# A change to a kernel

A Trainium2 kernel in raw Bass. Each change is traced through the code before it is run; then its result is given, and at the end why.

## The inputs

From the reference program:

~~~python
D_MODEL = 1024
BATCH = 1
SEQ = 512
DEPTH = 1
GRID_W = 64
CTX_LEN = 256
EPS = 1e-6
MLA_HEADS = 8
MLA_NOPE = 64
MLA_ROPE = 32
MLA_V_HEAD = 64
MLA_Q_LORA = 384
MLA_KV_LORA = 256
MLA_WIDTH = MLA_HEADS * MLA_V_HEAD
MLA_SCALE = (MLA_NOPE + MLA_ROPE) ** -0.5
ROPE_AXIS_DIM = MLA_ROPE // 2
ROPE_THETA = 10000.0
Q_BLOCK = 128
GLA_HEADS = 4
GLA_HEAD_K = 128
GLA_HEAD_V = 128
GLA_KEY = GLA_HEADS * GLA_HEAD_K
GLA_VALUE = GLA_HEADS * GLA_HEAD_V
GLA_QSCALE = GLA_HEAD_K ** -0.5
GATE_RANK = 16
GATE_NORM = 16.0
GLA_CHUNK = 64
D_FF = 2816
CONV_W = 3
IN_SPLITS = (MLA_Q_LORA, MLA_KV_LORA, MLA_ROPE, GLA_KEY, GLA_KEY, GLA_VALUE, GLA_VALUE, 2 * GATE_RANK, 2 * D_MODEL)
IN_COLS = sum(IN_SPLITS)
DEPTH_2 = 4
N_MIXERS = 3
N_A = (DEPTH_2 + 2) // 3
N_B = (DEPTH_2 + 1) // 3
N_C = DEPTH_2 // 3
D_RNN = 1280
A_HEADS = 16
A_HEAD_DIM = D_RNN // A_HEADS
A_CONV = 4
LRU_C = 8.0
D_SGU = D_MODEL
SGU_CHUNK = 128
SGU_GROUPS = 8
SGU_GROUP_DIM = D_SGU // SGU_GROUPS
C_CONV = 3
def setup_inputs(seed=0):
    out = dict(first_inputs(seed))
    for name, value in second_inputs(seed + 1).items():
        if name != "x":
            out[name + "_2"] = value
    return out
def setup_inputs(seed=0):
    import zlib
    import numpy as np
    out = dict(_drawn_inputs(seed))
    spreads = {}
    factors = {'b_ada': 2.752,
     'norm1_g': 3.047,
     'q_norm_g': 8.0,
     'kv_norm_g': 7.597,
     'gla_b_decay': 6.361,
     'gla_norm_g': 6.332,
     'conv_b': 39.556,
     'a_gate_a_b_2': 3.757,
     'norm2_g': 7.045}
    for name, (base, spread) in spreads.items():
        noise = np.random.default_rng([zlib.crc32(name.encode()), seed]).standard_normal(out[name].shape)
        drawn = base * np.exp(spread * noise) if base else spread * noise
        out[name] = jnp.asarray(drawn.astype(out[name].dtype))
    for name, factor in factors.items():
        out[name] = (out[name] * factor).astype(out[name].dtype)
    return out
~~~

## The kernel

This version passes the check below. Parts that the changes do not touch are left out, as marked.

~~~python
from contextlib import ExitStack
import numpy as np
import concourse.bass as bass
from concourse import mybir
F32 = mybir.dt.float32
F32R = mybir.dt.float32r
ALU = mybir.AluOpType
ACT = mybir.ActivationFunctionType
AX = mybir.AxisListType
P = 128
D = 1024
KT = D // P
T = 512
C = 256
TC = T + C
# ... lines 16 to 18 left out
SLOTS = 4
BANKS = 4
TP = 8
LAYERS = 4
RT = 1280 // P
# ... lines 24 to 30 left out
def own(gate, i):
    return ("own", (gate, i), None)
# ... lines 33 to 47 left out
QL, KVL = 384 // P, 256 // P
HEADS, NOPE, ROPE = 8, 64, 32
QK = NOPE + ROPE
MLA_SCALE = float(QK) ** -0.5
GH = 4
# ... lines 53 to 58 left out
GRID_W, GRID_H = 64, T // 64
ADA_SLOTS = 4
# ... lines 61 to 66 left out
OUT_AHEAD = OUT_Q + QL
AHEAD = [("q", 0), ("r", 0), ("r", 1)]
OUT_MISC = OUT_AHEAD + len(AHEAD)
# ... lines 70 to 72 left out
OUT_KVNORM = OUT_QNORM + 1
GLA_STEPS = 2 * GH
def gla_outputs():
    at, n = {part: OUT_AHEAD + i for i, part in enumerate(AHEAD)}, OUT_KVNORM + 2
    for name, i, count in gla_order():
        at[name, i] = n
# ... lines 79 to 121 left out
class Turn:
# ... lines 123 to 126 left out
    def value(self, count, per_turn=None):
        if self.it is None:
            return count
        return self.it * (self.rate if per_turn is None else per_turn) + count
def build(nc, io, names, upto=None, start_x=False):
    n_panels = io["weights"].shape[0]
    with ExitStack() as whole:
        def sem(name):
# ... lines 135 to 140 stand in the diff
        w_raw = sb("w_raw", [P, SLOTS, TP * P])
        w_hi = sb("w_hi", [P, SLOTS, TP * P], F32R)
        w_lo = sb("w_lo", [P, SLOTS, TP * P], F32R)
        table = sb("table", [P, names["width"]])
# ... lines 145 to 147 left out
        square = norms[:, 0:2, :]
# ... lines 149 to 152 left out
        def col(name, i=0):
            return table[:, names[name] + i:names[name] + i + 1]
# ... lines 155 to 168 left out
                cnv_hi=([P, KT, T], F32R), cnv_lo=([P, KT, T], F32R))
        M = memory
        acc = whole.enter_context(nc.psum_tensor("acc", [P, BANKS, T], F32))
        stat = whole.enter_context(nc.psum_tensor("stat", [P, T], F32))
# ... lines 173 to 178 stand in the diff
        out_taken = [sem(f"out_taken{b}") for b in range(BANKS)]
        const_in = sem("const_in")
        x_in = sem("x_in")
        squared = sem("squared")
# ... lines 183 to 242 left out
            first_out["mix", layer] = n
            n += (A_OUTS, B_OUTS, C_OUTS)[layer % 3]
            first_out["mlp", layer] = n
            n += M_OUTS
# ... lines 247 to 252 stand in the diff
            return acc[:, o % BANKS, :]
        def scan_input(half, i):
            if half == 0:
                return M["rec_u"][:, i, :]
# ... lines 257 to 259 left out
        def wait_made(eng, o, turn=None):
            eng.wait_ge(out_made, turn.value(o + 1) if turn else o + 1)
        def wait_taken(eng, o, turn=None):
            v = o // BANKS + 1
            eng.wait_ge(out_taken[o % BANKS], turn.value(v, turn.rate // BANKS) if turn else v)
# ... lines 265 to 282 left out
            if part in GATE_SIDE:
                return [side[:, 0, :], side[:, 1, :], stat[:, :], side[:, 2, :]][GATE_SIDE.index(part)]
            return bank(gate_out(inst, half, part))
        def wait_gate_made(eng, inst, half, part):
            if part in GATE_SIDE:
# ... lines 288 to 293 stand in the diff
            else:
                wait_taken(eng, gate_out(inst, half, ("x", i)))
        with ExitStack() as first:
            def fb(name, shape, dt=F32):
                return first.enter_context(nc.sbuf_tensor(name, shape, dt))
# ... lines 299 to 303 left out
            rope = fb("rope", [P, T])
# ... lines 305 to 309 left out
            with nc.sbuf_tensor("ada", [P, ADA_SLOTS, D], F32) as ada:
# ... lines 311 to 313 left out
            with ExitStack() as part:
                def fa(name, shape, dt=F32):
                    return part.enter_context(nc.sbuf_tensor(name, shape, dt))
                with ExitStack() as norm_part:
                    xc = norm_part.enter_context(nc.sbuf_tensor("xc", [P, KT, C], F32))
                    with nc.sbuf_tensor("ada_n", [P, 2, D], F32) as ada_n:
                        pass
                    norm_part.enter_context(nc.sbuf_tensor("ada_n_room", [P, 2, D], F32))
                    cvec = norm_part.enter_context(nc.sbuf_tensor("cvec", [P, D], F32))
                    norm_part.enter_context(nc.sbuf_tensor("mod_room", [P, D], F32))
                    mod_rows = norm_part.enter_context(nc.sbuf_tensor("mod_rows", [P, D], F32))
                    ada_more = norm_part.enter_context(nc.sbuf_tensor("ada_more", [P, ADA_FIRST - 2 - ADA_SLOTS, D], F32))
                with nc.sbuf_tensor("low_square", [P, QL * T + KVL * TC], F32) as low_square:
                    pass
                zb = fa("zb", [P, TC])
                ln = fa("ln", [P, TC])
                b_cum = fa("b_cum", [P, TC])
                kd = fa("kd", [P, TC])
                qe = fa("qe", [P, T])
                ke = fa("ke", [P, T])
                kd_tok = fa("kd_tok", [P, KB, P])
                a_t = fa("a_t", [P, 4, P])
# ... lines 336 to 347 stand in the diff
                reset = fa("reset", [P, TC + 1])
                gq = fa("gq", [P, 2, T])
                gr = fa("gr", [P, 2, T])
                chunk_decay = fa("chunk_decay", [P, 2, NCH])
            with ExitStack() as part:
                om_hi = fa("om_hi", [P, 4, T], F32R)
                om_lo = fa("om_lo", [P, 4, T], F32R)
                with ExitStack() as att:
                    def ft(name, shape, dt=F32):
                        return att.enter_context(nc.sbuf_tensor(name, shape, dt))
                    q_t = ft("q_t", [P, HEADS, T])
                    k_t = ft("k_t", [P, HEADS, TC])
                    v_mla = ft("v_mla", [P, KB, T])
                    with nc.sbuf_tensor("kv_hi", [P, KVL, TC], F32R) as kv_hi:
# ... lines 362 to 369 left out
            main.close()
            with ExitStack() as part:
                ff_hi = fa("ff_hi", [P, 2, 8, T], F32R)
                ff_lo = fa("ff_lo", [P, 2, 8, T], F32R)
                ff_conv = fa("ff_conv", [P, 2, T])
# ... lines 375 to 381 stand in the diff
               [(x_blocks[:, 12:16, :], norm_blocks[:, 0:2, :]), (norm_blocks[:, 2:6, :], norm_blocks[:, 6:8, :])]]
        def p_block(group, head, b):
            return p_t[group % 2][head][b // 4][:, b % 4, :]
        o_norm = square_sum
        key_spread = norms[:, 3:5, :].rearrange("p n t -> p (n t)")
        q_rope = [square[:, 0, :], rstd]
        kv_lo = om_lo[:, :, :].rearrange("p k t -> p (k t)")[:, 0:KVL * TC].rearrange("p (k t) -> p k t", k=KVL)
        tail = [t[:, :, :].rearrange("p k c -> p (k c)") for t in (hc_hi, hc_lo)]
        zq_hi = [tail[0][:, 3 * T:4 * T], tail[1][:, 0:T], tail[1][:, T:2 * T]]
        zq_lo = [tail[1][:, 2 * T:3 * T], tail[1][:, 3 * T:4 * T], zq_tail[:, :]]
        ada_slot = [ada[:, s, :] for s in range(ADA_SLOTS)]
        ada_slot += [ada_more[:, s, :] for s in range(ADA_FIRST - 2 - ADA_SLOTS)] + [ada_n[:, s, :] for s in range(2)]
# ... lines 394 to 399 stand in the diff
        vec_in = sem("vec_in")
        silu_made = sem("silu_made")
        ada_sums = sem("ada_sums")
        ada_kept = sem("ada_kept")
# ... lines 404 to 427 left out
        lr_hi = sem("lr_hi")
        lr_lo = sem("lr_lo")
        rope_in = sem("rope_in")
# ... lines 431 to 472 left out
        def first_block_sp(sp, load_panel):
            def load_ada(m):
# ... lines 475 to 479 left out
                sp.dma_start(ada_slot[slot], io["ada"][m]).then_inc(ada_in[slot], 16)
            sp.dma_start(x[:, 0:KT // 2, :], io["x"][:, 0:KT // 2, :]).then_inc(x_in, 16)
# ... lines 482 to 487 left out
            sp.dma_start(xc[:, :, :], io["ctx"]).then_inc(ctx_in, 16)
            sp.dma_start(cvec[:, :], io["cvec"]).then_inc(vec_in, 16)
            for n in range(2, SLOTS):
                load_panel(sp, n, n)
            for n in range(SLOTS, 2 * SLOTS):
                sp.wait_ge(panel_made, n - SLOTS + 1)
                load_panel(sp, n % SLOTS, n)
            for i, m in enumerate(range(ADA_FIRST, 6 * KT)):
                load_ada(m)
                if i % 4 == 3:
                    n = 2 * SLOTS + i // 4
                    sp.wait_ge(panel_made, n - SLOTS + 1)
                    load_panel(sp, n % SLOTS, n)
        def first_block_pe(pe, turn, next_tile, mm, begin_out, project, tile, norm_sum, skip_to_panel):
# ... lines 502 to 528 left out
            def first_two():
                a, b = begin_out(), begin_out()
                pe.wait_ge(panel_made, 1)
                for k in range(KT + SECOND_LAG):
# ... lines 533 to 541 left out
                    if j == 0:
                        pe.wait_ge(panel_made, 2)
                    if j >= 0:
                        cols = slice(P * j, P * j + P)
                        ins = mm(b, w_hi[:, 1, cols], h_hi[:, j, :], j == 0, False)
                        if j == KT - 1:
                            ins.then_inc(panel_used, 1)
# ... lines 549 to 565 left out
            for k in range(KT):
                pe.wait_ge(squared, KT + k + 1)
                pe.matmul(stat[:, 0:C], ones[:, :], ctx_squares[:, k, :], start=(k == 0), stop=(k == KT - 1)).then_inc(summed, 1)
# ... lines 569 to 575 left out
            for k in range(KT):
                if k % 2 == 0:
                    slot, _ = next_tile()
                    tile[0] += TP - 1
                cols = slice(T * (k % 2), T * (k % 2) + T)
                for tb in range(KB):
                    hi, lo = (h_hi, h_lo) if tb < 4 else (hc_hi, hc_lo)
# ... lines 583 to 591 left out
            def token_sums(tiles, n, at):
                out = begin_out()
                for b in range(n):
                    for k in range(tiles):
                        ins = pe.matmul(out[:, P * b:P * b + P], low_square[:, at(k, b):at(k, b) + P], ones[:, :],
                                        start=(k == 0), stop=(k == tiles - 1))
                ins.then_inc(out_made, 1)
            token_sums(QL, 4, lambda k, b: T * k + P * b)
            token_sums(KVL, 4, lambda k, b: QL * T + TC * k + P * b)
            token_sums(KVL, KB - 4, lambda k, b: QL * T + TC * k + T + P * b)
            def gla_part(name, i):
                assert turn.out == OUT_GLA[name, i]
                if name == "k":
                    both(h_parts, hc_parts, T, C)
                if name in ("q", "r"):
# ... lines 607 to 619 stand in the diff
                    if i == 0:
                        pe.wait_ge(small_in, 16)
                    for b0, b1 in ((0, 4), (4, KB)):
                        out = begin_out()
                        for b in range(b0, b1):
# ... lines 625 to 656 left out
                if name == "spread":
                    pe.wait_ge(head_diag, i + 1)
                    out = begin_out()
                    pe.matmul(out[:, :], ones[:, :], square[:, i % 2, :], start=True, stop=True).then_inc(out_made, 1)
# ... lines 661 to 696 left out
            for pair in range(HEADS // 2):
                both([(kv_hi[:, k, 0:T], kv_lo[:, k, 0:T]) for k in range(KVL)],
                     [(kv_hi[:, k, T:TC], kv_lo[:, k, T:TC]) for k in range(KVL)], T, C,
                     (lambda k: pe.wait_ge(lr_lo, QL + k + 1)) if pair == 0 else None)
            slot, _ = next_tile()
# ... lines 702 to 726 left out
            def values(group, blocks):
                pair, half = group // 2, group % 2
                if blocks[0] == 0:
                    pe.wait_ge(turned_taken, GROUP * (group + 1))
                    if group == 0:
                        wait_taken(pe, OUT_V + KB - 1)
                        pe.wait_ge(gla_y, GH)
                    if half == 0 and pair >= 2:
                        pe.wait_ge(om_lo_made, pair - 1)
                for b in blocks:
                    for head in range(2):
                        rows = slice(64 * head, 64 * head + 64)
# ... lines 739 to 788 left out
        def first_block_act(act, feed):
# ... lines 790 to 793 left out
            def link(ins):
                steps[0] += 1
                ins.then_inc(act_chain, 1)
                act.wait_ge(act_chain, steps[0])
            act.dma_start(c_cols[:, :, :], io["c_cols"]).then_inc(c_in, 16)
            act.dma_start(x[:, KT // 2:, :], io["x"][:, KT // 2:, :]).then_inc(x_in, 16)
            act.dma_start(identity[:, :], io["identity"]).then_inc(small_in, 16)
            act.dma_start(rope[:, :], io["rope"]).then_inc(mix_in, 16)
# ... lines 802 to 805 left out
            def sq(k, norm, src):
# ... lines 807 to 809 left out
                act.activation(squares(norm, k), src[:, k, 0:w], ACT.Square).then_inc(squared, 1)
            def root_of(norm):
# ... lines 812 to 820 left out
                act.activation(root[:, 0:w], stat[:, 0:w], ACT.Sqrt, bias=col("eps"), scale=1.0 / D).then_inc(root_made, 1)
            def modulated(n0, src, hi):
                for k in range(KT):
                    act.wait_ge(n_scaled_made, n0 + k + 1)
                    act.activation(hi[:, k, :], src[:, k, :], ACT.Copy).then_inc(h_hi_made, 1)
# ... lines 826 to 829 left out
            act.activation(mod_rows[:, 0:T], ada_rows, ACT.Copy).then_inc(ada_kept, 1)
            act.wait_ge(rstd_made, 1)
            for k in range(KT):
                act.wait_ge(n_scaled_made, k + 1)
                act.activation(h_hi[:, k, :], x[:, k, :], ACT.Copy).then_inc(h_hi_made, 1)
# ... lines 835 to 837 left out
            def take(o, out, func=ACT.Copy, width=T, **kw):
                wait_made(act, o)
                act.activation(out, bank(o)[:, 0:width], func, **kw).then_inc(out_taken[o % BANKS], 1)
            def take_root(o, out, n, count):
                wait_made(act, o)
                act.activation(out, bank(o)[:, 0:P * n:P], ACT.Sqrt, bias=col("eps"), scale=1.0 / count).then_inc(out_taken[o % BANKS], 1)
            def gla_take(name, h):
# ... lines 845 to 855 left out
                if name == "r":
                    if h >= 2:
                        act.wait_ge(gla_y, h - 1)
                    take(o, gr[:, h % 2, :], func=ACT.Silu)
            root_of(1)
            for m in range(2):
                take(OUT_Q + m, z_q[:, m, :])
            act.wait_ge(vec_in, 16)
            act.activation(cvec[:, :], cvec[:, :], ACT.Silu).then_inc(silu_made, 1)
            modulated(KT, xc, hc_hi)
# ... lines 866 to 875 stand in the diff
            for o in [*range(OUT_Q, OUT_AHEAD), *range(OUT_KV, OUT_GV)]:
                wait_taken(act, o)
            for k in range(QL):
                act.activation(low_square[:, T * k:T * k + T], z_q[:, k, :], ACT.Square)
            for k in range(KVL):
                at = QL * T + TC * k
                ins = act.activation(low_square[:, at:at + TC], z_kv[:, k, :], ACT.Square)
            ins.then_inc(lr_sq, 1)
            for tb in range(4):
                take(OUT_GV + tb, v_tok[:, tb, :])
# ... lines 886 to 889 left out
            def gate_logs(u):
# ... lines 891 to 899 left out
                act.activation(ln[:, :], ln[:, :], ACT.Ln, bias=col("one")).then_inc(gla_ln, 1)
# ... lines 901 to 914 left out
            def head_square(h):
# ... lines 916 to 918 left out
                act.activation(square[:, h % 2, :], side[:, h % 2, :], ACT.Square).then_inc(gla_sq, 1)
# ... lines 920 to 932 left out
            def head_output_high(h):
                act.wait_ge(gla_y, h + 1)
                act.activation(og_hi[:, h, :], o_norm[:, :], ACT.Copy).then_inc(og_hi_made, 1)
# ... lines 936 to 941 left out
            for u in range(GLA_STEPS):
# ... lines 943 to 961 left out
                if u == GLA_STEPS - 3:
                    for k in range(QL):
                        act.activation(zq_hi[k], z_q[:, k, :], ACT.Copy, scale=col("q_norm", k)).then_inc(lr_hi, 1)
# ... lines 965 to 967 left out
            act.dma_start(rope_q[:, :, :], io["rope_q"]).then_inc(rope_in, 16)
# ... lines 969 to 973 left out
            for k in range(KVL):
                act.activation(kv_hi[:, k, :], z_kv[:, k, :], ACT.Copy).then_inc(lr_hi, 1)
# ... lines 976 to 979 left out
            for pair in range(HEADS // 2):
# ... lines 981 to 985 left out
                act.activation(q_t[0:64, 2 * pair + 1, :], bank(o)[64:P, :], ACT.Copy).then_inc(out_taken[o % BANKS], 1)
            for pair in range(HEADS // 2):
# ... lines 988 to 990 left out
                act.activation(k_t[0:64, 2 * pair + 1, 0:T], bank(o)[64:P, :], ACT.Copy).then_inc(out_taken[o % BANKS], 1)
# ... lines 992 to 994 left out
            def exps(u):
# ... lines 996 to 999 left out
                for i, (c0, c1) in enumerate(((0, T), (T, TC))):
                    act.activation(prob[:, u % 2, c0:c1], bank(o + i)[:, 0:c1 - c0], ACT.Exp, scale=score_scale[:, 0, qb:qb + 1],
                                   bias=att_stat[:, u % 2, 1:2], accum_out=att_stat[:, u % 2, 2 + i:3 + i])\
                       .then_inc(out_taken[(o + i) % BANKS], 1)
            def pair_high(pair):
                act.wait_ge(att_o, pair + 1)
                act.activation(om_hi[:, pair, :], side[:, pair % 2, :], ACT.Copy).then_inc(om_hi_made, 1)
            exps(0)
            for u in range(UNITS):
# ... lines 1009 to 1016 left out
                act.activation(high_blocks[:, :, cols], stat[:, 0:2 * P].rearrange("p (b q) -> p b q", b=2),
                               ACT.Copy).then_inc(turned_taken, 1)
            pair_high(HEADS // 2 - 1)
            for k in range(KT):
                act.dma_start(x[:, k, :], io["x"][:, k, :]).then_inc(x_in, 16)
# ... lines 1022 to 1024 left out
            act.activation(rec_cl[:, 1, :], rec_cl[:, 0, :], ACT.Ln, bias=col("one")).then_inc(rec_cl_ln, 1)
            for m in range(KT):
# ... lines 1027 to 1032 left out
                act.activation(mg_hi[:, m, :], gate_m[:, m % 2, :], ACT.Copy).then_inc(mg_hi_made, 1)
# ... lines 1034 to 1037 left out
            for k in range(KT):
                act.wait_ge(n_scaled_made, 2 * KT + k + 1)
                act.activation(h_hi[:, k, :], spare_bank[k % 2], ACT.Identity, bias=mod[:, 3 * KT + k, 0:1]).then_inc(h_hi_made, 1)
            def high(group, i):
                j = FF1_GROUPS[group][i]
                wait_taken(act, out_ff_up(group) + 2 * i + 1)
                act.activation(ff_hi[:, group % 2, i, :], spare_bank[j % 2], ACT.Copy).then_inc(ff_hi_made, 1)
# ... lines 1045 to 1054 left out
            for k in range(KT):
                wait_taken(act, o + k)
                act.wait_ge(summed, KT * NORM0 + k - 1)
                act.activation(spare_bank[k % 2], x[:, k, :], ACT.Square, scale=col("final1", k)).then_inc(squared, 1)
# ... lines 1059 to 1064 left out
                act.activation(h_hi[:, k, :], x[:, k, :], ACT.Copy, scale=gain2[:, KT + k:KT + k + 1]).then_inc(h_hi_made, 1)
        last_of = [slice(CHUNK - 1, CHUNK), slice(0, 1)]
        def first_block_dve(dve, feed, feed_low):
            steps = [0]
            def link(ins):
                steps[0] += 1
                ins.then_inc(dve_chain, 1)
                dve.wait_ge(dve_chain, steps[0])
            def take(ins, o):
                ins.then_inc(out_taken[o % BANKS], 1)
                wait_taken(dve, o)
            def own(ins, s, count):
                ins.then_inc(s, 1)
                dve.wait_ge(s, count)
# ... lines 1079 to 1095 left out
            def modulated(n0, src, hi, lo, s):
                for k in range(KT + 1):
# ... lines 1098 to 1100 left out
                    if k:
                        dve.wait_ge(h_hi_made, n0 + k)
                        dve.tensor_tensor(lo[:, k - 1, :], src[:, k - 1, :], hi[:, k - 1, :].bitcast(F32),
                                          ALU.subtract).then_inc(h_lo_made, 1)
# ... lines 1105 to 1111 left out
            def gains(s):
                dve.wait_ge(ada_turned, 1)
                at = names["b_ada"]
# ... lines 1115 to 1130 left out
            modulated(KT, xc, hc_hi, hc_lo, 1)
            dve.wait_ge(silu_made, 2)
            dve.wait_ge(h_lo_made, 2 * KT)
            for m in range(ADA_FIRST, ADA_FIRST + KT):
                ada_product(m)
# ... lines 1136 to 1149 stand in the diff
            link(dve.tensor_tensor(mod[:, ADA_FIRST:, 0], products[:, ADA_FIRST:, 0],
                                   table[:, names["b_ada"] + ADA_FIRST:names["b_ada"] + 6 * KT], ALU.add))
            own(dve.scalar_tensor_tensor(out=gain2[:, 0:KT], in0=mod[:, 4 * KT:5 * KT, 0], scalar=1.0,
                                         in1=table[:, names["norm2"]:names["norm2"] + KT], op0=ALU.add, op1=ALU.mult),
                gains_made, 3)
            own(dve.tensor_tensor(gain2[:, KT:2 * KT], table[:, names["final1"]:names["final1"] + KT],
# ... lines 1156 to 1271 left out
            for k in range(KVL):
                dve.wait_ge(lr_hi, QL + k + 1)
# ... lines 1274 to 1353 left out
            for k in range(KT + 1):
# ... lines 1355 to 1359 left out
                if k:
                    dve.wait_ge(h_hi_made, 2 * KT + k)
                    dve.scalar_tensor_tensor(out=h_lo[:, k - 1, :], in0=spare_bank[(k - 1) % 2], scalar=mod[:, 3 * KT + k - 1, 0:1],
                                             in1=h_hi[:, k - 1, :].bitcast(F32), op0=ALU.add, op1=ALU.subtract).then_inc(h_lo_made, 1)
            def grid(ap):
                return ap.rearrange("p (r c) -> p r c", r=GRID_H)
            def convolved(o, j):
                src, conv = grid(bank(o)), grid(ff_conv[:, j % 2, :])
# ... lines 1368 to 1370 left out
                for tap in around:
                    r, c = tap // 3 - 1, tap % 3 - 1
                    r0, r1, c0, c1 = max(0, -r), GRID_H - max(0, r), max(0, -c), GRID_W - max(0, c)
# ... lines 1374 to 1388 left out
            def up(group):
                first, n = out_ff_up(group), len(FF1_GROUPS[group])
# ... lines 1391 to 1399 left out
            def both_sums(k):
# ... lines 1401 to 1415 left out
                dve.scalar_tensor_tensor(out=h_lo[:, k, :], in0=x[:, k, :], scalar=gain2[:, KT + k:KT + k + 1],
                                         in1=h_hi[:, k, :].bitcast(F32), op0=ALU.mult, op1=ALU.subtract).then_inc(h_lo_made, 1)
# ... lines 1418 to 1429 left out
        def load_panel(eng, slot, panel):
            eng.dma_start(w_raw[:, slot, :], io["weights"][panel].rearrange("p t c -> p (t c)")).then_inc(raw_in[slot], 16)
        block = whole.enter_context(nc.Block())
        @block.sync
        def _(sp):
            sp.dma_start(table[:, :], io["table"]).then_inc(const_in, 16)
            sp.dma_start(ones[:, :], io["ones"]).then_inc(const_in, 16)
            sp.dma_start(sgu_mask[:, :], io["sgu_mask"]).then_inc(const_in, 16)
            if start_x:
                for k in range(KT):
                    sp.dma_start(x[:, k, :], io["x"][:, k, :]).then_inc(x_in, 16)
# ... lines 1441 to 1447 left out
            with sp.Fori(0, turns) as it:
                for slot in range(SLOTS):
                    sp.wait_ge(panel_made, it * SLOTS + (lead - SLOTS + slot + 1))
                    load_panel(sp, slot, it * SLOTS + (lead + slot))
            for n in range(lead + SLOTS * turns, n_panels):
                sp.wait_ge(panel_made, n - SLOTS + 1)
                load_panel(sp, n % SLOTS, n)
            for k in range(KT):
                sp.wait_ge(scaled, k + 1)
                sp.dma_start(io["out"][:, k, :], x[:, k, :]).then_inc(result_out, 16)
            sp.wait_ge(result_out, 16 * KT)
        @block.gpsimd
        def _(pool):
            half = TP * P // 2
            def high(slot):
                pool.tensor_scalar(w_hi[:, slot, 0:half], w_raw[:, slot, 0:half], 1.0, 1.0, ALU.mult, ALU.mult)
# ... lines 1464 to 1478 stand in the diff
            for n in range(SLOTS - 1):
                low_then_high(n, n + 1, 16, None)
            first = SLOTS - 1
            turns = (n_panels - 1 - first) // SLOTS
            with pool.Fori(0, turns) as it:
                for j in range(SLOTS):
                    low_then_high((first + j) % SLOTS, it * SLOTS + (first + j + 1), it * 16 + 32, it * SLOTS + (j + 1))
            for n in range(first + SLOTS * turns, n_panels):
# ... lines 1487 to 1489 left out
        def _(pe):
# ... lines 1491 to 1494 left out
            def next_tile():
# ... lines 1496 to 1498 left out
                if t % TP == 0:
                    pe.wait_ge(panel_made, turn.value(t // TP + 1))
                    pending[0] = t >= TP
                return slot, slice(P * (t % TP), P * (t % TP) + P)
            def mm(out, lhs, rhs, start, stop, group=False):
                ins = pe.matmul(out, lhs, rhs, start=start, stop=stop, skip_group_check=group)
                if pending[0]:
                    ins.then_inc(panel_used, 1)
# ... lines 1507 to 1511 left out
            def begin_out():
                o = turn.out
                turn.out += 1
                if o >= BANKS:
                    v = o // BANKS
                    pe.wait_ge(out_taken[o % BANKS], turn.value(v, turn.rate // BANKS))
# ... lines 1518 to 1530 left out
            def down_in_two(parts, ready):
                outs = []
                for ks in (range(0, HALF), range(HALF, len(parts))):
                    for i in range(BANKS):
# ... lines 1535 to 1537 left out
                        for k in ks:
# ... lines 1539 to 1541 left out
                            hi, lo = parts[k]
# ... lines 1543 to 1558 left out
            def recurrent(inst, norm):
# ... lines 1560 to 1570 left out
                def gate_products(half):
# ... lines 1572 to 1585 left out
                    for kind, a, b in GATE_STEPS:
                        slot, cols = next_tile()
                        if kind == "own":
# ... lines 1589 to 1592 left out
                            hi, lo = rec[m]
# ... lines 1594 to 1609 left out
                for half in range(2):
                    for m in range(HALF):
# ... lines 1612 to 1615 left out
                        if half == 0 and m == 0:
                            norm_sum(norm)
                            if inst == 0:
                                pe.wait_ge(own_summed, KT)
                                pe.matmul(side[:, 0, :], ones[:, :], square[:, 0, :], start=True, stop=True).then_inc(own_stat, 1)
# ... lines 1621 to 1626 left out
            def spatial(norm):
                for half in range(2):
                    outs = []
                    for k in range(KT):
                        if k % 2 == 0:
                            slot, _ = next_tile()
# ... lines 1633 to 1708 left out
        def _(act):
            def feed(k, norm, gain, x_ready, h_free):
# ... lines 1711 to 1714 left out
                if gain is not None:
                    if k == 0 and h_free:
                        wait_made(act, h_free - 1)
                    act.activation(h_hi[:, k, :], x[:, k, :], ACT.Copy, scale=col(*gain_at(gain, k))).then_inc(h_hi_made, 1)
# ... lines 1719 to 1724 left out
            def recurrent(inst, layer, norm):
                o = first_out["mix", layer]
                cl = first = RT * inst
                def conv_high(m):
                    act.wait_ge(rec_conv, RT * inst + m + 1)
                    act.activation(conv_bank(inst, m), M["rec_x"][:, m, :], ACT.Copy)
                    act.activation(M["rec_hi"][:, m, :], M["rec_x"][:, m, :], ACT.Copy).then_inc(rec_hi_made, 1)
                def gates(half):
                    for part in GATE_TAKEN:
# ... lines 1734 to 1736 left out
                        if gate == "x":
                            act.activation(out, out, ACT.Sigmoid, bias=col("a_gate_x_b", RT * inst + m)).then_inc(rec_ig, 1)
# ... lines 1739 to 1742 left out
                        else:
                            ins.then_inc(out_taken[gate_out(inst, half, part) % BANKS], 1)
# ... lines 1745 to 1765 left out
                def roots(half, part):
                    for i in part:
                        act.wait_ge(rec_ratio, first + HALF * half + i + 1)
# ... lines 1769 to 1881 left out
        def _(dve):
# ... lines 1883 to 1909 left out
            def recurrent(inst, layer, norm):
                o = first_out["mix", layer]
                norm_rstd(norm)
                first = RT * inst
# ... lines 1914 to 2047 left out
            def spatial(layer, norm):
# ... lines 2049 to 2063 left out
                for kind, g in SPATIAL_ORDER:
                    if kind == "u":
                        wait_made(dve, o)
                        dve.tensor_tensor(M["sgu_u"][:, g, :], bank(o), rstd[:, :], ALU.mult).then_inc(out_taken[o % BANKS], 1)
# ... lines 2068 to 2077 left out
                    ins.then_inc(out_taken[o % BANKS], 1)
# ... lines 2079 to 2086 left out
            def short_conv(layer, norm):
# ... lines 2088 to 2091 left out
                for m in range(KT):
# ... lines 2093 to 2097 left out
                    dve.tensor_tensor(g, bank(o), rstd[:, :], ALU.mult).then_inc(out_taken[o % BANKS], 1)
                    taken(o)
                    wait_made(dve, o + 1)
                    dve.tensor_tensor(xv, bank(o + 1), rstd[:, :], ALU.mult).then_inc(out_taken[(o + 1) % BANKS], 1)
# ... lines 2102 to 2107 left out
                    for j in range(1, C_TAPS):
                        dve.wait_ge(cnv_step, n0 + 1 + j)
                        dve.scalar_tensor_tensor(out=c, in0=p[:, j:j + T], scalar=w[j], in1=c,
                                                 op0=ALU.mult, op1=ALU.add).then_inc(cnv_step, 1)
                    wait_made(dve, o + 2)
                    dve.tensor_tensor(b, bank(o + 2), rstd[:, :], ALU.mult).then_inc(out_taken[(o + 2) % BANKS], 1)
# ... lines 2114 to 2121 left out
            def hidden(o, j, half, made, turn=None):
# ... lines 2123 to 2125 left out
                dve.scalar_tensor_tensor(out=M["relu"][:, o % 4, :], in0=bank(o), scalar=0.0, in1=rstd[:, :],
                                         op0=ALU.max, op1=ALU.mult).then_inc(out_taken[o % BANKS], 1)
                dve.wait_ge(hid_hi_made, turn.value(made + 1) if turn else made + 1)
                if turn is None:
                    hi, lo = M["hid_hi"][:, half, j, :], M["hid_lo"][:, half, j, :]
                else:
                    hi, lo = (M[n][:, half, bass.ds(turn.it * SLOTS + j, 1), :].rearrange("p a t -> p (a t)")
# ... lines 2133 to 2197 left out
def gate_part(gate_w, m, k):
    tile = np.zeros((P, P), gate_w.dtype)
    for h in range(gate_w.shape[0]):
        r0, r1 = max(80 * h, P * k), min(80 * h + 80, P * k + P)
        c0, c1 = max(80 * h, P * m), min(80 * h + 80, P * m + P)
# ... lines 2203 to 2264 left out
def second_constants(g):
    w_s, bias = g["b_w_s_2"][0], g["b_s_bias_2"][0]
# ... lines 2267 to 2272 left out
def input_columns(w_in):
    sizes = {"q": 384, "kv": 256, "rope": ROPE, "gq": 512, "gk": 512, "gv": 512, "gr": 512, "glow": 32, "gates": 2 * D}
    out, at = {}, 0
# ... lines 2276 to 2293 left out
    out.append(packed(np.concatenate([panels_by_column(uq, 0, QL, m) for m in range(HEADS)])))
    ukv = g["w_ukv"][0].reshape(KVL * P, HEADS, 2, 64)
    uk, uv = (ukv[:, :, i].reshape(KVL * P, HEADS * 64) for i in range(2))
    out.append(packed(np.concatenate([panels_by_column(uk, 0, KVL, m) for m in range(HEADS // 2)])))
# ... lines 2298 to 2300 left out
        out.append(packed(np.concatenate([panels_by_column(g[n][0], 0, 4, m) for n in ("w_br_mla", "w_br_gla")])))
# ... lines 2302 to 2315 left out
def ada_tile(w, m):
    if m < ADA_FIRST:
        pair, group = m // ADA_GROUPS, m % ADA_GROUPS
        part = w[2 * P * pair:2 * P * (pair + 1), T * group:T * (group + 1)]
        return part.reshape(2, P, T).transpose(1, 0, 2).reshape(P, D)
    return w[:, P * m:P * m + P].T
def first_constants(g):
    t = np.arange(T)
    inv_freq = (10000.0 ** (-np.arange(0, 16, 2, dtype=np.float32) / 16)).astype(np.float32)
    place = [(t // GRID_W).astype(np.float32), (t % GRID_W).astype(np.float32)]
    rope = np.zeros((P, T), np.float32)
    for r in range(ROPE):
        angle = place[r // 16] * inv_freq[r % 8]
        rope[64 + r] = np.cos(angle)
# ... lines 2330 to 2344 stand in the diff
        "ada": np.stack([ada_tile(np.asarray(g["w_ada"][0]), m) for m in range(6 * KT)]),
        "c_cols": np.stack([g["c"][0].reshape(KT, P).T, np.asarray(g["c_ctx"]).reshape(KT, P).T] + 30 * [np.zeros((P, KT), np.float32)], 2),
    }
def kernel(**inputs):
    import concourse.bacc as bacc
    from concourse.bass_utils import run_bass_kernel_spmd
    g = {name: np.asarray(a) for name, a in inputs.items()}
# ... lines 2352 to 2362 left out
    io = {name: nc.dram_tensor(f"in_{name}", a.shape, F32, kind="ExternalInput").ap() for name, a in data.items()}
    io["out"] = nc.dram_tensor("out", (P, KT, T), F32, kind="ExternalOutput").ap()
# ... lines 2365 to 2368 left out
~~~

## The check

Each version is built for the chip and then run in the instruction-level simulator with its race detector on. The run must end, and the outputs must be finite and agree with the reference within bounds. A version can fail by a data race, a semaphore race, a deadlock, NaN or inf, wrong values, a read of memory that it has not written, or a refusal by the build. The simulator fills memory that was never written with NaN and refuses most reads of bytes that still belong to an earlier tile. The race detector takes semaphore waits and drains, with what follows from them, as order. Queue order serves between TensorE's matmuls and transposes, except in the row-tile case below; on another engine it does not order a compute instruction's write after an earlier compute instruction's read, whatever the distance. It also counts as data races, when nothing orders them, two engines on one PSUM bank and 32-partition quadrant, reads included; two matmuls from different row tiles of one tiling mode into one bank and quadrant; and two Pool instructions in which different Q7 cores both read or both write the same 16 partitions, the cores being counted from each operand's start partition. A wait on an engine's compute instruction covers its earlier compute instructions. Most reads of SBUF or PSUM bytes last written under another tensor's name are refused, padding included.

## Change 1, to the kernel above

~~~diff
--- before.py
+++ after.py
@@ -135,6 +135,8 @@
             return whole.enter_context(nc.semaphore(name))
         def sb(name, shape, dt=F32):
             return whole.enter_context(nc.sbuf_tensor(name, shape, dt))
+        with nc.sbuf_tensor("x_head", [P, KT * T - 2 * GH * P], F32), nc.sbuf_tensor("decay_w", [96, 2, GH * P], F32R) as decay_w:
+            pass
         x = sb("x", [P, KT, T])
         h_hi = sb("h_hi", [P, KT, T], F32R)
         h_lo = sb("h_lo", [P, KT, T], F32R)
@@ -173,6 +175,7 @@
         side = whole.enter_context(nc.psum_tensor("side", [P, 3, T], F32))
         raw_in = [sem(f"raw_in{s}") for s in range(SLOTS)]
         hi_made = sem("hi_made")
+        slot_free = sem("slot_free")
         panel_made = sem("panel_made")
         panel_used = sem("panel_used")
         out_made = sem("out_made")
@@ -247,6 +250,8 @@
         last_norm = n
         CONSTS = 48
         NORM0 = 0 if start_x else FIRST_NORMS
+        EARLY, LATE = slice(0, T // 2), slice(T // 2, T)
+        SPLIT = KT - SLOTS
         PE_NORMS = 0 if start_x else 2
         H_SKIP = 0
         def bank(o):
@@ -288,6 +293,19 @@
                 eng.wait_ge(rec_side_made, len(GATE_SIDE) * (2 * inst + half) + GATE_SIDE.index(part) + 1)
             else:
                 wait_made(eng, gate_out(inst, half, part))
+        def half_of_panel(pe, first, i, cols, out, parts, ready=None):
+            if cols == EARLY:
+                pe.wait_ge(panel_made, first + i + 1)
+            for k, (hi, lo) in enumerate(parts):
+                slot, at = (first + i) % SLOTS, slice(P * k, P * k + P)
+                if ready:
+                    ready(k)
+                ins = pe.matmul(out, w_hi[:, slot, at], hi[:, cols], start=(k == 0), stop=False)
+                if k == 0 and (cols == EARLY) == (i == 0):
+                    ins.then_inc(panel_used, 1)
+                pe.matmul(out, w_hi[:, slot, at], lo[:, cols], start=False, stop=False)
+                ins = pe.matmul(out, w_lo[:, slot, at], hi[:, cols], start=False, stop=(k == TP - 1))
+            return ins
         def wait_inner(eng, inst, half, i):
             if i < X_SIDE:
                 eng.wait_ge(rec_inner, X_SIDE * (2 * inst + half) + i + 1)
@@ -336,12 +354,12 @@
                 state = fa("state", [P, T // CHUNK, P])
                 hc_hi = fa("hc_hi", [P, KT, C], F32R)
                 hc_lo = fa("hc_lo", [P, KT, C], F32R)
-                glow = fa("glow", [64, TC])
+                glow_f = fa("glow_f", [3 * ROPE, TC], F32R)
                 v_tok = fa("v_tok", [P, KB, GH * P])
                 gk = fa("gk", [P, 2, TC])
                 with nc.sbuf_tensor("zq_tail", [P, T], F32R) as zq_tail:
                     pass
-                decay_w = fa("decay_w", [P, GH * P])
+                glow_b = fa("glow_b", [3 * ROPE, TC], F32R)
                 with nc.sbuf_tensor("rope_q", [P, 2, T], F32) as rope_q:
                     pass
                 intra_mask = fa("intra_mask", [P, 2, P])
@@ -375,7 +393,9 @@
         x_flat = x[:, :, :].rearrange("p k t -> p (k t)")
         z_kv = x_flat[:, 0:KVL * TC].rearrange("p (k t) -> p k t", k=KVL)
         z_q = x_flat[:, KVL * TC:KVL * TC + QL * T].rearrange("p (k t) -> p k t", k=QL)
-        k_rope = x_flat[64:96, KVL * TC + QL * T:KVL * TC + QL * T + TC]
+        k_rope = x_flat[96:P, KVL * TC + QL * T:KVL * TC + QL * T + TC]
+        decay_raw = gk[0:96, :, 0:GH * P]
+        glow = [(glow_f, slice(0, 32), slice(32, 64)), (glow_b, slice(32, 64), slice(0, 32))]
         x_blocks = x_flat.rearrange("p (b q) -> p b q", q=C)
         norm_blocks = norms[:, 0:4, :].rearrange("p n (b q) -> p (n b) q", q=C)
         p_t = [[(x_blocks[:, 0:4, :], x_blocks[:, 4:6, :]), (x_blocks[:, 6:10, :], x_blocks[:, 10:12, :])],
@@ -394,6 +414,9 @@
         ada_in = [sem(f"ada_in{s}") for s in range(ADA_FIRST)]
         ada_used = sem("ada_used")
         ctx_in = sem("ctx_in")
+        decay_hi_made = sem("decay_hi_made")
+        decay_lo_made = sem("decay_lo_made")
+        glow_hi_made = sem("glow_hi_made")
         small_in = sem("small_in")
         mix_in = sem("mix_in")
         c_in = sem("c_in")
@@ -607,13 +630,12 @@
                     project(h_parts)
                 if name == "gate":
                     h, d = i // 2, i % 2
-                    rows = slice(32 * d, 32 * d + 17)
                     if i == 0:
                         wait_taken(pe, OUT_MISC + 1)
-                        pe.wait_ge(mix_in, 64)
+                        pe.wait_ge(decay_lo_made, 1)
                     for c0, c1 in ((0, T), (T, TC)):
                         out = begin_out()
-                        pe.matmul(out[:, 0:c1 - c0], decay_w[rows, P * h:P * h + P], glow[rows, c0:c1], start=True,
+                        pe.matmul(out[:, 0:c1 - c0], decay_w[:, d, P * h:P * h + P], glow[d][0][:, c0:c1], start=True,
                                   stop=True).then_inc(out_made, 1)
                 if name == "turned":
                     pe.wait_ge(gla_kd, i + 1)
@@ -866,10 +888,19 @@
             take(OUT_Q + 2, z_q[:, 2, :])
             for name, h in AHEAD:
                 gla_take(name, h)
-            act.dma_start(decay_w[0:64, :], io["decay_w"]).then_inc(mix_in, 16)
+            act.dma_start(decay_raw, io["decay_w"]).then_inc(mix_in, 16)
             act.dma_start(intra_mask[:, :, :], io["intra_mask"]).then_inc(mix_in, 16)
             act.dma_start(reset[:, :], io["reset"]).then_inc(mix_in, 16)
+            act.wait_ge(mix_in, 64)
+            act.activation(decay_w[:, :, :], decay_raw, ACT.Copy).then_inc(decay_hi_made, 1)
             act.wait_ge(h_lo_made, 2 * KT)
+            for o, c0, c1 in ((OUT_MISC, 0, T), (OUT_MISC + 1, T, TC)):
+                wait_made(act, o)
+                for d, (tile, hi, _) in enumerate(glow):
+                    rows = slice(32 * d, 32 * d + 32)
+                    for to in (hi, slice(64, 96)):
+                        ins = act.activation(tile[to, c0:c1], bank(o)[rows, 0:c1 - c0], ACT.Identity, bias=col("glow_one")[rows, :])
+                ins.then_inc(glow_hi_made, 1)
             for m in range(KVL):
                 take(OUT_KV + 2 * m, z_kv[:, m, 0:T])
                 take(OUT_KV + 2 * m + 1, z_kv[:, m, T:TC], width=C)
@@ -1136,14 +1167,24 @@
             dve.wait_ge(mix_in, 64)
             wait_made(dve, OUT_MISC)
             lat, con = bank(OUT_MISC), bank(OUT_MISC + 1)
-            link(dve.tensor_scalar(glow[:, 0:T], lat[0:64, :], col("glow_one")[0:64, :], None, ALU.add))
-            link(dve.tensor_tensor(square[64:96, 1, :], lat[96:P, :], rope[96:P, :], ALU.mult))
-            take(dve.tensor_tensor(k_rope[:, 0:T], lat[64:96, :], rope[64:96, :], ALU.mult), OUT_MISC)
-            link(dve.tensor_tensor(k_rope[:, 0:T], k_rope[:, 0:T], square[64:96, 1, :], ALU.add))
+            def glow_low(src, c0, c1):
+                for d, (tile, hi, lo) in enumerate(glow):
+                    rows = slice(32 * d, 32 * d + 32)
+                    ins = dve.scalar_tensor_tensor(out=tile[lo, c0:c1], in0=src[rows, 0:c1 - c0], scalar=col("glow_one")[rows, :],
+                                                   in1=tile[hi, c0:c1].bitcast(F32), op0=ALU.add, op1=ALU.subtract)
+                return ins
+            dve.wait_ge(decay_hi_made, 1)
+            dve.tensor_tensor(decay_w[64:96, :, :], decay_raw[64:96, :, :], decay_w[64:96, :, :].bitcast(F32),
+                              ALU.subtract).then_inc(decay_lo_made, 1)
+            link(dve.tensor_tensor(square[96:P, 1, :], lat[96:P, :], rope[96:P, :], ALU.mult))
+            link(dve.tensor_tensor(k_rope[:, 0:T], lat[64:96, :], rope[64:96, :], ALU.mult))
+            link(dve.tensor_tensor(k_rope[:, 0:T], k_rope[:, 0:T], square[96:P, 1, :], ALU.add))
+            dve.wait_ge(glow_hi_made, 1)
+            take(glow_low(lat, 0, T), OUT_MISC)
             wait_made(dve, OUT_MISC + 1)
             link(dve.tensor_copy(k_rope[:, T:TC], con[64:96, 0:C]))
-            own(dve.tensor_scalar(glow[:, T:TC], con[0:64, 0:C], col("glow_one")[0:64, :], None, ALU.add),
-                out_taken[(OUT_MISC + 1) % BANKS], 1)
+            dve.wait_ge(glow_hi_made, 2)
+            take(glow_low(con, T, TC), OUT_MISC + 1)
             for m in range(ADA_FIRST + KT, 6 * KT):
                 ada_product(m)
             dve.wait_ge(ada_used, made[0])
@@ -1464,15 +1505,15 @@
                 pool.tensor_scalar(w_hi[:, slot, half:], w_raw[:, slot, half:], 1.0, 1.0, ALU.mult, ALU.mult).then_inc(hi_made, 1)
             def low_then_high(slot, made, landed, used):
                 after = (slot + 1) % SLOTS
-                if landed is not None:
-                    pool.wait_ge(raw_in[after], landed)
-                if used is not None:
-                    pool.wait_ge(panel_used, used)
                 pool.wait_ge(hi_made, made)
                 pool.tensor_tensor(w_lo[:, slot, 0:half], w_raw[:, slot, 0:half], w_hi[:, slot, 0:half].bitcast(F32), ALU.subtract)
                 pool.tensor_tensor(w_lo[:, slot, half:], w_raw[:, slot, half:], w_hi[:, slot, half:].bitcast(F32),
                                    ALU.subtract).then_inc(panel_made, 1)
                 if landed is not None:
+                    pool.wait_ge(raw_in[after], landed)
+                    if used is not None:
+                        pool.wait_ge(panel_used, used)
+                    pool.sem_inc(slot_free, 1)
                     high(after)
             pool.wait_ge(raw_in[0], 16)
             high(0)
@@ -2330,15 +2371,15 @@
         rope[96 + r] = np.sin(angle) * (-1 if r % 16 < 8 else 1)
     s, c = np.arange(P)[:, None], np.arange(P)[None, :]
     same = s // CHUNK == c // CHUNK
-    decay_w = np.zeros((64, GH * P), g["gla_w_decay"].dtype)
+    decay_w = np.zeros((3, 32, 2, GH * P), g["gla_w_decay"].dtype)
     for d in range(2):
-        decay_w[32 * d:32 * d + 16] = g["gla_w_decay"][0, d]
-        decay_w[32 * d + 16] = np.asarray(g["gla_b_decay"])[0, d].reshape(-1)
+        decay_w[:, 0:16, d] = g["gla_w_decay"][0, d]
+        decay_w[:, 16, d] = np.asarray(g["gla_b_decay"])[0, d].reshape(-1)
     tiles = lambda a: np.asarray(a).T.reshape(KT, P, -1).transpose(1, 0, 2)
     return {
         "x": tiles(g["x"][0]), "ctx": tiles(g["ctx"][0]),
         "identity": np.eye(P, dtype=np.float32), "rope": rope,
-        "rope_q": np.stack([np.tile(rope[r:r + ROPE], (4, 1)) for r in (64, 96)], 1), "decay_w": decay_w,
+        "rope_q": np.stack([np.tile(rope[r:r + ROPE], (4, 1)) for r in (64, 96)], 1), "decay_w": decay_w.reshape(96, 2, GH * P),
         "intra_mask": np.stack([same & (s <= c), same & (s >= c)], 1).astype(np.float32),
         "reset": np.broadcast_to(np.isin(np.arange(TC + 1), [*range(0, T + 1, CHUNK), TC], invert=True).astype(np.float32), (P, TC + 1)),
         "cvec": np.broadcast_to(g["c"][0][None], (P, D)),
~~~

### Trace

1. The diff, in order.
 - `x_head` (3072 words) and `decay_w` [96,2,512] F32R are opened and closed ahead of `x`, so `decay_w` lies on words 3072 to 4095 of `x`.
 - New semaphore `slot_free`; new names `EARLY`, `LATE`, `SPLIT` and the function `half_of_panel`.
 - `glow` becomes `glow_f` (96 rows, 768 words). The old `decay_w` (512 words) becomes `glow_b` (768 words).
 - `k_rope` moves to partitions 96:128; `decay_raw` is a view of `gk`; `glow` becomes a list.
 - Three new semaphores; the PE gate matmul takes K=96 F32R operands.
 - ACT rounds `decay_w` and writes the high rows of glow; DVE writes the low rows and `decay_w[64:96]`.
 - Pool's waits move after the low half; the host `decay_w` becomes (96, 2, 512).

2. `decay_w` against `x`. `z_kv` is words 0–1535, `z_q` 1536–3071 and `k_rope` 3072–3839 on partitions 96–127. `decay_w` is partitions 0–95 from word 3072, so these are disjoint. Could the old `x` tiles 6 and 7 still be in use by DVE? ACT writes `decay_w` after `take(OUT_Q + 2, ...)`, whose `wait_made` follows PE's use of every `h_hi` and `h_lo` tile, so the reads of `x` are over. Later use as `p_t` and the reload of `x` come in attention, after the gates.

3. `decay_raw` lies in `gk`, whose first real content is the "k" output. The DMA counts are rope, decay, mask and reset: 4 × 16 = 64, matching `act.wait_ge(mix_in, 64)`. DVE's read of `decay_raw` precedes its `take` of OUT_MISC, which PE needs before that bank is reused; ACT's `wait_taken` loop over OUT_KV also stands before the printed v_tok takes. No fault shows.

4. Arithmetic of the gate. For d=0 the rows are hi, lo, hi; for d=1 they are lo, hi, hi. `decay_w` rows are hi, hi, then raw minus hi. The sum is hi·hi + hi·lo + lo·hi in either case. Rows 17 to 31 have zero weight; they multiply finite projection values. K=96 from partition 0 is legal.

5. PSUM sharing. ACT reads rows 0:64 of bank OUT_MISC while DVE reads `lat[96:P]` and `lat[64:96]`. The Trainium skill's PSUM page states that engines on different 32-partition quadrants of one bank do not collide. DVE's `glow_low(lat, ...)` follows `glow_hi_made` 1, and the second follows 2, so the shared quadrants are ordered.

6. DVE quadrants. In `glow_low` the scalar starts at 32d and `in1=tile[hi]` starts at 0 for d=0 and 32 for d=1, equal to it. `decay_raw[64:96]` and `decay_w[64:96]` agree, as do `k_rope` and `square[96:P]`. These operands are legal.

7. Deadlock? ACT posts `decay_hi_made` before waiting `h_lo_made` 2*KT, and DVE posts those before waiting for it. No cycle results.

8. Pool. `low_then_high` now forms the low of panel n before waiting for raw n+1. The low half writes `w_lo[slot]`, whose previous use was covered when `high(slot)` was released one call earlier (for j=0, it=0: high of panel 4 waits `panel_used` 1). `slot_free` has no printed waiter. The last trips keep the same pairing. `half_of_panel` has no printed caller.

9. Does the growth of 256 words move anything that relied on its address? The first `part` is fully printed up to `chunk_decay`. In words, with CHUNK 64: zb, ln, b_cum and kd end at 3072; qe and ke at 4096; kd_tok at 4864; a_t at 5376; state (8·128) at 6400; hc_hi at 8448; hc_lo at 10496; glow at 11264; v_tok at 14336; gk at 15872.
 - Before: decay_w ends at 16384, so `rope_q` was 16384–17407, over intra_mask and reset.
 - After: glow_b ends at 16640, so `rope_q` is 16640–17663.
 CHUNK's own line is left out; GLA_CHUNK is 64, and the `same` mask inside 128 rows fits that.

10. The second `part` starts at the same base: om_hi 2048, om_lo to 4096, q_t to 8192, k_t (8·768) to 14336, v_mla (6·512) to 17408. `kv_hi`, [P,2,768], is 17408–18943. Before the change `rope_q` ended exactly where `kv_hi` begins. Now 17408–17663 belongs to both: `rope_q[:, 1, 256:512]` and `kv_hi[:, 0, 0:256]`.

11. Are the two alive together? ACT issues `act.dma_start(rope_q[:, :, :], io["rope_q"]).then_inc(rope_in, 16)`, then, five left-out lines later, `act.activation(kv_hi[:, k, :], z_kv[:, k, :], ACT.Copy).then_inc(lr_hi, 1)`, and only afterwards takes the query outputs into `q_t`. `rope_q` serves the queries' rotation and `kv_hi` the keys' projections after it, so their lives overlap. For k=0 the copy writes words 17408–18175, which include the end of the DMA's destination.

12. Does anything order these two writes? The queue does not: a DMA's landing is known only by its full semaphore count, as the Trainium skill's DMA page says. No printed ACT line waits on `rope_in`; lines 969–973 are left out. Without such a wait, DMA and ACT write the same bytes unordered. With one, a later DVE read of `rope_q` would meet bytes last written as `kv_hi`, so the overlap fails either way unless the rotation were already over.

13. `zq_tail` now lies on the first 512 words of `glow_b`; its previous neighbour was `decay_w`. Both have the same last reader, gate i=7 (d=1), so that reuse keeps its order. `gq`, `gr` and `reset` shift by 256 words but still overlap the same later tensor.

14. Weighing: the gate rewrite itself holds together. The extra 256 words push `rope_q` into `kv_hi`. The first meeting is the `kv_hi` copy against the `rope_q` DMA, expected as a data race; a refused read under another name is the next candidate, should a left-out wait order the writes.

Verdict before the run: it fails with a data race (chance of passing: 22 in 100).

### Result

The version failed with a data race.

~~~text
RaceCondition: Single-core race (core 0)
WRITE(kv_hi) without proper synchronization with prior op WRITE(rope_q) that updates rope_in to 16, but this WRITE only waited on rope_in >= 0. The prior op is SDMA packets on HWDGE queue of Activation (qActDynamicHW) engines 0,1,2,3,4,5,6,7,8,9,10,11,12,13,14,15 (#7 on engine 0).
Prior Instruction I-13282 : ACT DMACopy wait:S[out_taken3]>=21 out=[dt.float32@rope_q_set:[[1024, 128], [1, 1024]]] in=[dt.float32@in_rope_q_set:[[1024, 128], [1, 1024]]] queue=qActDynamicHW mode=Copy oob_is_err=True cce_op=AluOpType.bypass single_packet=False ant_dge_precooked=True  update:S[rope_in]+=16
Current Instruction I-13290 : ACT Activation wait:S[out_taken3]>=22 out=[dt.float32r@kv_hi_set:[[1536, 128], [1, 768]]] in=[dt.float32@x_set:[[4096, 128], [1, 768]], 0, 1, 0] func=ActivationFunctionType.Copy  update:S[lr_hi]++1
~~~

## Trying a fix

Steps 10 to 12 hold: I-13290's first `kv_hi` tile, 768 words, meets I-13282's `rope_q`, and the message's `rope_in >= 0` shows no wait for 16. The wider `glow_b` set it off. `rope_q` must end at 17408 again, clear of `zq_tail`, so it must start at 16384.

~~~diff
--- before.py
+++ after.py
@@ -358,9 +358,7 @@
                 v_tok = fa("v_tok", [P, KB, GH * P])
                 gk = fa("gk", [P, 2, TC])
-                with nc.sbuf_tensor("zq_tail", [P, T], F32R) as zq_tail:
+                with nc.sbuf_tensor("zq_tail", [P, T], F32R) as zq_tail, nc.sbuf_tensor("rope_q", [P, 2, T], F32) as rope_q:
                     pass
                 glow_b = fa("glow_b", [3 * ROPE, TC], F32R)
-                with nc.sbuf_tensor("rope_q", [P, 2, T], F32) as rope_q:
-                    pass
                 intra_mask = fa("intra_mask", [P, 2, P])
                 reset = fa("reset", [P, TC + 1])
~~~

Opening `rope_q` behind `zq_tail` puts it at 16384 to 17407, next to both neighbours. It now covers the last 256 words of `glow_b`, but its DMA is issued after the loop over the gate steps, so gate 7 has likely been read out. `reset` reaches further under `kv_hi`, again after that loop. No count changes. A fault hidden in attention or in the reuse of `x` over `decay_w` is the remaining risk; a pass is likelier. Chance of passing: 84 in 100.

The patched version passed the check.

The pass confirms the cause and the new address. The patch cures the fault by separating the buffers, adds no wait and keeps the whole change. That gate 7 has read `glow_b` before the DMA rests on left-out lines; the run reported no race there. "so it must start at 16384" holds only for a place between `zq_tail` and `kv_hi`. No other printed place needs mending; the patched version was not run on a chip.

## Why change 1 failed

The Trainium skill's DMA page decides the case: a DMA's data has landed only once its full semaphore count arrives, and issue order on ACT's queue is not that. Before the change nothing ordered these two writes either; disjoint addresses protected them. A chip could be harmed: a late DMA overwrites `kv_hi`, or `kv_hi` overwrites the end of `rope_q`, probably before the rotation reads it (those lines are not printed).

The trace in hindsight. The forecast before the run was right, and by the real cause. Steps 9 to 11 decided it and hold on a recount; the patched version passed with the old address restored.

Step 9 took CHUNK as 64 from the input constants, since its line is left out. Step 12 left open a wait in lines 969–973; the message settles that ACT had waited for no `rope_in` count there. Step 11's purpose for `rope_q` is inferred from its name. Step 13's "still overlap the same later tensor" holds for `reset` and `gq` against `kv_hi`; the upper words of `gr` pass 18943, where the tensors are left out.

To carry over. When a buffer in a hand-stacked allocation grows, recompute the start and end of every buffer and overlay opened after it. Where the new range meets a tensor of another phase, check that waits order the accesses of the two, above all when a DMA fills one of them, and that no value still to be read is overwritten.
